# A change to a kernel

A Trainium2 kernel in raw Bass. Each change is traced through the code before it is run; then its result is given, and at the end why.

## The inputs

From the reference program:

~~~python
D_MODEL = 1024
BATCH = 1
SEQ = 256
DEPTH = 2
EPS = 1e-6
ROPE_THETA = 10000.0
D_FF = 2816
GDN_HEADS = 4
GDN_DK = 128
GDN_DV = 128
GDN_CONV = 4
GDN_CHUNK = 64
RET_HEADS = 4
RET_DK = 64
RET_DV = 128
RET_CHUNK = 64
DIL_HEADS = 4
DIL_DH = 128
DIL_PATTERNS = ((128, 1), (512, 4), (2048, 16))
DIFF_HEADS = 4
DIFF_DK = 64
DIFF_DV = 128
Q_BLOCK = 128
GDN_QK_W = GDN_HEADS * GDN_DK
GDN_V_W = GDN_HEADS * GDN_DV
GDN_CONV_W = 2 * GDN_QK_W + GDN_V_W
RET_QK_W = RET_HEADS * RET_DK
RET_V_W = RET_HEADS * RET_DV
IN0_SPLITS = (GDN_CONV_W, GDN_V_W, GDN_HEADS, GDN_HEADS, RET_QK_W, RET_QK_W, RET_V_W, RET_V_W)
IN0_W = sum(IN0_SPLITS)
MIX0_W = GDN_V_W + RET_V_W
DIL_W = DIL_HEADS * DIL_DH
DIFF_QK_W = DIFF_HEADS * 2 * DIFF_DK
DIFF_V_W = DIFF_HEADS * DIFF_DV
IN1_SPLITS = (DIL_W, DIL_W, DIL_W, DIFF_QK_W, DIFF_QK_W, DIFF_V_W)
IN1_W = sum(IN1_SPLITS)
MIX1_W = DIL_W + DIFF_V_W
MEM_LEN = 256
GROUP_WIDTH = D_MODEL // 2
D_MIX = 3 * GROUP_WIDTH
MOBA_HEAD_DIM = 64
def setup_inputs(seed=0):
    out = dict(first_inputs(seed))
    for name, value in second_inputs(seed + 1).items():
        if name != "x":
            out[name + "_2"] = value
    return out
def setup_inputs(seed=0):
    import zlib
    import numpy as np
    out = dict(_drawn_inputs(seed))
    spreads = {}
    factors = {'l0_ffn1_norm': 3.757,
     'l0_gdn_norm': 5.034,
     'l0_ffn2_norm': 6.21,
     'l1_ffn1_norm': 6.699,
     'l1_mix_norm': 3.939,
     'l1_lambda_q1': 5.287,
     'l1_lambda_k1': 7.792,
     'l1_lambda_q2': 4.146,
     'l1_lambda_k2': 7.163,
     'l1_diff_norm': 6.354,
     'l1_ffn2_norm': 8.0,
     'norm_g_2': 4.076,
     'moba_q_norm_2': 8.0,
     'moba_k_norm_2': 8.0,
     'hgrn_lb_logits_2': 3.26,
     'hgrn_o_norm_2': 6.318,
     'mem_norm_g_2': 8.0,
     'mem_q_norm_2': 8.0,
     'mem_k_norm_2': 8.0}
    for name, (base, spread) in spreads.items():
        noise = np.random.default_rng([zlib.crc32(name.encode()), seed]).standard_normal(out[name].shape)
        drawn = base * np.exp(spread * noise) if base else spread * noise
        out[name] = jnp.asarray(drawn.astype(out[name].dtype))
    for name, factor in factors.items():
        out[name] = (out[name] * factor).astype(out[name].dtype)
    return out
~~~

## The kernel

This version passes the check below. Parts that the changes do not touch are left out, as marked.

~~~python
import math
from contextlib import ExitStack
import numpy as np
import concourse.bass as bass
from concourse import mybir
F32 = mybir.dt.float32
F32R = mybir.dt.float32r
I32 = mybir.dt.int32
U32 = mybir.dt.uint32
ALU = mybir.AluOpType
ACT = mybir.ActivationFunctionType
AX = mybir.AxisListType.X
P = 128
SEQ = 256
TILES = SEQ // P
D = 1024
DC = D // P
# ... lines 18 to 22 left out
SLOTS = 3
# ... lines 24 to 29 left out
COUNTS = [("ffn0", 3 * UPS), ("in0", 14), ("out0", 4), ("ffn1", 3 * UPS), ("ffn2", 3 * UPS),
          ("in1", 12), ("out1", 4), ("ffn3", 3 * UPS), ("mem0", 4), ("in2_0", 20), ("out2_0", 6),
          ("mem1", 4), ("in2_1", 20), ("out2_1", 6)]
BASE = {}
PANELS = 0
for _name, _n in COUNTS:
    BASE[_name] = PANELS
    PANELS += _n
N_OF = dict(COUNTS)
# ... lines 39 to 53 left out
def tables():
# ... lines 55 to 59 left out
    def swap(n, half, signs=True, width=None):
# ... lines 61 to 66 left out
    def rope(dim):
# ... lines 68 to 82 left out
    cos64, sin64 = rope(64)
# ... lines 84 to 91 left out
    half = 8
# ... lines 93 to 118 left out
TABLE_W = max(t.shape[1] for t in TABLES[1:])
RESIDUALS = {"mix0": "ffn0", "ffn1": "out0", "ffn2": "ffn1", "mix1": "ffn2", "ffn3": "out1", "final": "ffn3",
# ... lines 121 to 127 stand in the diff
    return [[(engine, kind, (units[r - lag],)) for engine, kind, lag in steps if 0 <= r - lag < len(units)]
            for r in range(len(units) + max(lag for _, _, lag in steps))]
def lagged(steps, units):
    return sum(rounds(steps, units), [])
def merge(*chains):
    return [sum((c[i] for c in chains if i < len(c)), []) for i in range(max(map(len, chains)))]
def weave(chain, pieces, places):
    out, rest = [], []
    pieces = sorted(zip(places, range(len(pieces)), pieces))
# ... lines 137 to 157 left out
NORM_COLS = [("pe", "cn_sum", 1), ("act", "cn_sq", 0), ("act", "cn_rstd", 1), ("dve", "cn_use", 1)]
# ... lines 159 to 162 left out
ROPE = [("pe", "swap", 0), ("dve", "rope", 0)]
# ... lines 164 to 179 left out
    before = RESIDUALS.get(tag)
# ... lines 181 to 191 left out
    before = RESIDUALS.get(tag, "")
# ... lines 193 to 195 left out
def panel_steps(name, extra=None, start=0, stop=None):
    return sum(panel_list(name, extra, start, stop), [])
# ... lines 198 to 235 left out
def delta_rounds():
# ... lines 237 to 241 left out
    out += [both(("pe", "kk"), ("dve", "a_low")) + [("act", "silu", ("in0", 9)), ("act", "logs", ())],
# ... lines 243 to 245 left out
    doubling = [both(("pe", "turn_m"), ("act", "t_rows"), ("pool", "corner", 0))]
    for s in range(3):
# ... lines 248 to 263 stand in the diff
        out += [[], [("act", "f_ln2", (l,)), ("dve", "f_log2", (l,))]]
    out += [[("act", "k_gate", (l,)), ("dve", "cum_f", (l,))], [("pe", "diagonal", (l,)), ("dve", "diagonal_in", (l,))]]
# ... lines 266 to 295 left out
def late_splits(name):
    n = BASE[name] + N_OF[name]
    return splits(n + 1, n + 2)
# ... lines 299 to 309 left out
    return sum((columns(tag, b) for b in range(PAIRS)), [])
def scaled(tag):
    return sum(([("dve", "norm_x", (tag, b))] + columns(tag, b) for b in range(PAIRS)), [])
def order():
# ... lines 314 to 324 left out
    for p, (product, evacuate, *late) in enumerate(panel_list("in0", None, 0, 6)):
        out.append(("pe", "ab_mm", ()) if p == 1 else product)
        if p == 0:
            out += [("pe", "norm_sum", ("mix0",)), ("act", "rstd", ("mix0",))]
        his, los = [[x for x in late if x[0] == e] for e in ("act", "dve")]
        out += [evacuate] + his + [("act", "tap", (p,))]
        if p == 1:
            out += [("pe", "rstd_rows", ("mix0",)), ("dve", "rstd_cols", ("mix0",)), ("dve", "ab_scale", ()), ("act", "ab_exp", ()),
                    ("dve", "ab", ()), ("act", "softplus", ()), ("dve", "g", ())]
# ... lines 334 to 341 stand in the diff
    out += first[1:] + second[1:] + [("pe", "lam_sum", ()), ("pe", "rstd_rows", ("mix1",)), ("dve", "rstd_cols", ("mix1",))]
    out += others[0] + [("dve", "ropes_scaled", ()), ("act", "lam_exp", ()), ("dve", "lam", ())] + others[1]
    load, *stats = mem_norm(0)
    out += [s for s in stats if s[1] != "turn_x"]
    out += weave(rounds(ROPE, [("r64b", g) for g in (0, 2, 1, 3)]), panel_list("in1", None, 4, 8), range(4))
    ropes = [[(e, k, (("r128", g),)) for g in pair for e, k, _ in ROPE] for pair in ((0, 2), (1, 3))]
    heads = rounds(SCORES_FIRST, [("dif", h) for h in range(4)] + [("dil", h) for h in range(4)])
    pair = lambda *steps: [(e, k, (("fo", g),)) for e, k in steps for g in (0, 1)]
# ... lines 350 to 378 left out
            out += panel_steps("out2_1")
    for t in range(TILES):
        for half in range(2):
# ... lines 382 to 391 left out
def at(engine, kind, *args):
    return COUNT_AT[engine, kind, args]
def build(nc, x_in, mem_in, pos_in, panels, gains, small_in, tab0, tab1, tab2, tab3, out):
    with ExitStack() as ctx:
# ... lines 396 to 403 left out
        act_two = sb("act_two", [P, 12, 2, SEQ], F32R)
        act_hi, act_lo = act_two[:, :, 0], act_two[:, :, 1]
        g_two = sb("g_two", [P, 4, 2, SEQ], F32R)
        pair = sb("pair", [P, 2048])
# ... lines 408 to 412 left out
        table = sb("table", [P, TABLE_W])
# ... lines 414 to 418 left out
        ps = ctx.enter_context(nc.psum_tensor("ps", [P, 8, 512], F32))
# ... lines 420 to 426 left out
        def tab(s, name):
            a, n = PLACES[s][name]
            return table[:, a:a + n]
# ... lines 430 to 432 left out
        def region(a, *shape):
            n = int(np.prod(shape))
            v = work[:, a:a + n]
            if len(shape) == 2:
                return v.rearrange("p (a b) -> p a b", a=shape[0])
            if len(shape) == 3:
                return v.rearrange("p (a b c) -> p a b c", a=shape[0], b=shape[1])
            return v
        def grid(ap, a):
            return ap.rearrange("p (a b) -> p a b", a=a)
# ... lines 443 to 451 left out
        rqk = region(7216, 4, SEQ)
# ... lines 453 to 462 left out
        m_mat = region(14384, TILES, 4, P)
        v_beta = region(0, TILES, 4, P)
# ... lines 465 to 471 stand in the diff
        dv = region(3072, TILES, 512)
        dqk = region(7168, 8, SEQ)
# ... lines 474 to 498 left out
        half_mean, rstd, sumsq = stat[:, 0:2], stat[:, 2:4], stat[:, 98:102]
# ... lines 500 to 510 left out
        pe_done, act_done, dve_done, pool_done = (done[e] for e in ("pe", "act", "dve", "pool"))
        act_chain, dve_chain = sem("act_chain"), sem("dve_chain")
        panel_loaded = [sem(f"panel_loaded_{i}") for i in range(SLOTS)]
        panel_hi, panel_lo, panel_used = sem("panel_hi"), sem("panel_lo"), sem("panel_used")
# ... lines 515 to 517 left out
        first_hi, first_lo = sem("first_hi"), sem("first_lo")
# ... lines 519 to 522 left out
        loads = ["gains", "const"] + [a[0] for e, k, a in ORDER if k == "load"]
        loaded = {n: sem(f"loaded_{n}") for n in loads}
        stored = sem("stored")
        bank_ready = sem("bank_ready")
        def evac(name, k):
# ... lines 528 to 534 stand in the diff
            ropes["r64b", g] = (dqk[:, 2 * g:2 * g + 2], tab(2, "swap64"), tab(2, "cos64"), tab(2, "sin64"), 6 + g // 2,
                                evac("in1", g))
            for l in range(2):
                unit_ = ((f"mq{l}", f"mk{l}")[g // 2], g % 2)
                ropes[unit_] = (mo_qk[:, 2 * g:2 * g + 2], tab(3, "swapp"), cos_a, sin_a, 2 + g // 2, ("dve", "cn_use", unit_))
        rope_list = [a for e, k, a in ORDER if k == "swap"]
# ... lines 541 to 589 left out
        def score_bank(unit, m, back=False):
# ... lines 591 to 621 left out
                dest[f"in2_{l}", 6 + k] = (blocks(mo_qk, k), "cols", ACT.Copy)
        for k in range(6):
# ... lines 624 to 637 stand in the diff
        def blocks_again(k):
            return g_two[:, 0:4] if k == 2 else act_two[:, 8:12]
# ... lines 640 to 652 stand in the diff
            return ps[:, (0 if tag == "ffn0" else 4) + b]
        def rows_of(tag):
            return mem0_rows if tag == "mem0" else xn_rows
        def column_of(tag, c):
            if tag == "ffn0" or tag.startswith("mem"):
                return turned(tag, c // 2)[:, SEQ * (c % 2):SEQ * (c % 2) + SEQ], ("pe", "turn_x", tag, c // 2)
# ... lines 659 to 677 left out
        def of(j, const, step):
            return const if j is None else j * step + const
        def steps(engine, handlers):
            for e, kind, args in ORDER:
                if e == engine:
                    handlers[kind](*args)
        def delta_bank(t, i):
            return (0, 1, 2, 6, 7, 3)[3 * t + i]
        def out_block(l, b):
            first = (FIRST_SLOT[f"pre{l}"] + (b if b < 4 else b - 4)) % 12
# ... lines 688 to 700 left out
        def _(sp):
# ... lines 702 to 709 left out
            def load_panel(n):
                if n >= SLOTS:
                    sp.wait_ge(panel_lo, n - SLOTS + 1)
                s, (kind, i, b) = n % SLOTS, part_of(n)
                if kind in ("early", "late"):
                    a = 0 if kind == "early" else D // 2
                    for m in range(2):
                        to = raw[:, s, 1024 * m:1024 * m + 1024].rearrange("p (c d) -> p c d", c=2)
                        low = panels[b + 6 * i + 3 * m + 4].rearrange("p (c d) -> p c d", c=2)
# ... lines 719 to 724 stand in the diff
        @block.gpsimd
        def _(pool):
            def load(tag):
                if tag == "tab1":
                    pool.wait_ge(panel_used, 2)
# ... lines 730 to 736 left out
            def corner(s, t):
                pool.wait_ge(dve_done, at("dve", "base16", t))
                pool.wait_ge(pe_done, at("pe", "double_y", s - 1, t) if s else at("pe", "pow4", t))
                nc.gpsimd.tensor_tensor(pw_n[:, t], a_low[:, t], spread(tab(1, ("e16", "e32", "e64")[s]), 4), ALU.mult).then_inc(pool_done, 1)
# ... lines 741 to 747 left out
            def add(tag, b):
                pool.wait_ge(act_done, at("act", "sq", tag, b))
                if b > 1:
                    pool.wait_ge(pool_done, at("pool", "add", tag, b - 1))
                nc.gpsimd.tensor_tensor(pair[:, 0:512], pair[:, 0:512], pair[:, 512 * b:512 * b + 512], ALU.add).then_inc(pool_done, 1)
            def store(t, half):
# ... lines 754 to 760 left out
        def _(pe):
# ... lines 762 to 777 left out
            def up(slot, bank, form, n, j=None, step=0, parts=(0, 1), slots=range(DC)):
                pe.wait_ge(panel_lo, of(j, n + 1, step))
# ... lines 780 to 782 left out
                if parts[-1] == 1:
                    ins.then_inc(panel_used, 1)
            def up_by_column(slot, bank, form, n, tag):
                pe.wait_ge(panel_lo, n + 1)
                if tag.startswith("mem"):
                    pe.wait_ge(dve_done, at("dve", "x_lo", tag, 7 if tag == "mem0" else 3))
# ... lines 789 to 792 left out
                ins.then_inc(panel_used, 1)
            def up_two(slot, bank, n, j=None, step=0, slots=range(DC), tag=None, columns=range(DC)):
                if n > 1:
                    pe.wait_ge(panel_lo, of(j, n + 1, step))
                for c in columns:
                    if n < 2 and c % 2 == 0:
                        pe.wait_ge(first_lo if c < DC - 2 else panel_lo, 3 * n + c // 2 + 1 if c < DC - 2 else n + 1)
                    if tag:
                        pe.wait_ge(dve_done, at("dve", "x_lo", tag, c))
                    w = [weight(slot, c, P * half, P, UPW) for half in (0, 1)]
                    for half in (0, 1):
                        pe.matmul(grid(ps[:, bank + half], 2), w[half][0], act_two[:, slots[c]], start=c == 0, stop=False)
                    for half in (0, 1):
# ... lines 806 to 821 stand in the diff
                    for half in range(2):
                        for c in range(2):
                            l = [a[:, c, P * t:P * t + P] for a in parts]
                            ins = three(ps[:, 2 * t + half], l, weight(slot, c, 512 * half, 512, D),
                                        first and c == 0, last and c == 1)
                        if last and (t, half) != (TILES - 1, 1):
                            ins.then_inc(bank_ready, 1)
                ins.then_inc(panel_used, 1)
            def gate_first(f, b):
# ... lines 831 to 835 left out
            def down_half(f, p, upper, g, quarters, first, last):
                n = BASE[f"ffn{f}"] + p
                for d in range(4):
                    bank = 4 * upper + d
# ... lines 840 to 851 left out
            def ffn(f):
                b, c = BASE[f"ffn{f}"], f * UPS
                for p in range(2, FFN_LOOP):
                    kind, i = FFN_PARTS[p]
                    if kind == "gate":
                        if gate_bank(f, i - 1) == 4:
                            pe.wait_ge(gate_added, c + i)
# ... lines 859 to 866 stand in the diff
                            pe.wait_ge(dve_done, at("dve", "keep_x", PAIRS - 1))
                        pe.wait_ge(panel_lo, b + p + 1)
                        pe.wait_ge(gate_ready, c + 2 * i + 2)
                        down_half(f, p, 0, [blocks_of(2 * i), blocks_of(2 * i + 1)], range(4), i == 0, False).then_inc(panel_used, 1)
            def up_first(f):
                n = BASE[f"ffn{f}"] + 1
                up_two(n % SLOTS, up_bank(f, 0), n, slots=[slot_of(f"ffn{f}", i) for i in range(DC)])
            def ffn_down(f, p):
                kind, i = FFN_PARTS[p]
                c = f * UPS
                pe.wait_ge(panel_lo, BASE[f"ffn{f}"] + p + 1)
                if kind == "both":
                    pe.wait_ge(gate_ready, c + UPS)
                    down_half(f, p, 0, [blocks_of(UPS - 1)], (0, 2), False, True)
                    down_half(f, p, 1, [blocks_of(UPS - 1)], (1, 3), False, False).then_inc(panel_used, 1)
                else:
                    g = [blocks_of(2 * i), blocks_of(2 * i + 1)]
                    if i in AGAIN.values():
# ... lines 885 to 907 stand in the diff
                    tag = {"in0": "mix0", "in1": "mix1", "in2_0": "pre0", "in2_1": "pre1"}.get(name, name)
                    if k >= 2:
                        e, *read = evac(name, k - 2)
                        pe.wait_ge(done[e], at(e, *read))
                    elif name.startswith("in2"):
                        pe.wait_ge(act_done, at("act", "evacuate", "mem" + name[-1], k + 2))
                    if k:
                        up(n % SLOTS, bank_of(name, k), dest[name, k][1], n, parts=parts, slots=[slot_of(tag, i) for i in range(DC)])
                    else:
# ... lines 917 to 922 stand in the diff
                n = len(GAINS)
                for c in range(DC):
                    ins = pe.transpose(ps[:, 7, n * c:n * c + n], gain_rows[:, P * c:P * c + P], ident[0:n, 0:n])
                ins.then_inc(pe_done, 1)
            def turn_x(tag, b):
# ... lines 928 to 931 left out
                if tag == "mem0":
                    pe.wait_ge(dve_done, at("dve", "residual", "ffn3", b // 2))
                if tag == "mem1":
                    pe.wait_ge(dve_done, at("dve", "gate_out", ("matt0", 1)))
# ... lines 936 to 940 left out
            def turn_back(b):
                if b < 2:
                    pe.wait_ge(act_done, at("act", "cn_rstd", ("sq1", b)))
# ... lines 944 to 950 left out
            def norm_sum(tag):
                pe.wait_ge(pool_done, at("pool", "add", tag, PAIRS - 1))
# ... lines 953 to 956 left out
                pe.matmul(o, cst("ones"), pair[:, SEQ:2 * SEQ], start=False, stop=True).then_inc(pe_done, 1)
            def rstd_rows(tag):
                pe.wait_ge(act_done, at("act", "rstd", tag))
# ... lines 960 to 962 left out
            def ab_mm():
                n = BASE["in0"] + 1
                pe.wait_ge(dve_done, at("dve", "residual", "ffn0", 3))
                pe.wait_ge(dve_done, at("dve", "wab_lo"))
                pe.wait_ge(panel_lo, n + 1)
# ... lines 968 to 972 left out
                used.then_inc(panel_used, 1)
# ... lines 974 to 993 left out
            def turn_k():
# ... lines 995 to 1027 left out
            def double_y(s, t):
# ... lines 1029 to 1032 left out
                else:
                    pe.wait_ge(dve_done, at("dve", "doubled", s - 1, t))
                heads(ps[:, delta_bank(t, 0)], lambda h: pw_n[:, t, h], lambda h: m_mat[:, t, h]).then_inc(pe_done, 1)
            def double(s, t):
# ... lines 1037 to 1041 left out
            def u(t):
                if t == 0:
                    pe.wait_ge(dve_done, at("dve", "doubled", 2, 1))
                else:
                    pe.wait_ge(dve_done, at("dve", "v_less"))
                heads(ps[:, t], lambda h: m_mat[:, t, h], lambda h: v_beta[:, t, h]).then_inc(pe_done, 1)
            def state_mm():
                pe.wait_ge(act_done, at("act", "v_new", 0))
                heads(ps[:, 0], lambda h: k_dec[:, h], lambda h: v_new[:, 0, h]).then_inc(pe_done, 1)
            def from_state():
                pe.wait_ge(act_done, at("act", "state_copy"))
                heads(ps[:, 1], lambda h: qk[:, 4 + h, tok(1)], lambda h: state[:, h]).then_inc(pe_done, 1)
            def delta_out(g):
                pe.wait_ge(act_done, at("act", "v_new", 1))
                pe.wait_ge(dve_done, at("dve", "q_decayed"))
# ... lines 1057 to 1062 left out
            def ret_scores(h):
                pe.wait_ge(dve_done, at("dve", "rope", ("r64", 1)))
                if h >= 2:
                    pe.wait_ge(dve_done, at("dve", "ret_decay", h - 2))
                r = slice(64 * (h % 2), 64 * (h % 2) + 64)
                q, k = rqk[r, h // 2], rqk[r, 2 + h // 2]
                pe.matmul(ps[:, 2 + h % 2, 0:SEQ], k[:, 0:P], q, start=True, stop=True)
                pe.matmul(ps[:, 2 + h % 2, SEQ:384], k[:, P:SEQ], q[:, P:SEQ], start=True, stop=True).then_inc(pe_done, 1)
            def weighted(o, v0, v1, first, second, full=False):
                pe.matmul(o, v0, first, start=True, stop=False, skip_group_check=True)
# ... lines 1073 to 1080 stand in the diff
                if rope_index[unit] >= 2:
                    pe.wait_ge(dve_done, at("dve", "rope", rope_list[rope_index[unit] - 2][0]))
                for t_ in ("tab1", "tab2", "tab3"):
                    if unit[0] in {"tab1": ("r64",), "tab2": ("r128", "r64b"), "tab3": ("mq0", "mk0", "mq1", "mk1")}[t_]:
# ... lines 1085 to 1090 stand in the diff
                pe.wait_ge(act_done, at("act", "cn_sq", unit))
                if unit[0] in ("mq0", "mq1") and unit[1] == 0:
                    pe.wait_ge(dve_done, at("dve", "level_in", int(unit[0][2]), 7))
                if unit[0] == "fo":
                    pe.wait_ge(dve_done, at("dve", "mask_max", ("dil", 3)))
                if unit[0][:2] == "sq":
                    pe.wait_ge(act_done, at("act", "evacuate", "in2_" + unit[0][2], 18 + unit[1]))
                pe.matmul(ps[:, bank], ones, sq[norm_index[unit] % 2], start=True, stop=True).then_inc(pe_done, 1)
            def scores(unit):
# ... lines 1100 to 1102 left out
                if unit[0].startswith("moba") and unit[1] < 2:
                    pe.wait_ge(act_done, at("act", "cn_rstd", ("ho" + unit[0][4], 1)))
# ... lines 1105 to 1107 left out
                for m, (q, k) in enumerate(maps):
                    bank = ps[:, score_bank(unit, m)]
# ... lines 1110 to 1113 left out
            def turn_p(unit):
# ... lines 1115 to 1118 left out
                p, bank = probs[:, i % 2, 0], ps[:, 2 + i % 2]
# ... lines 1120 to 1128 left out
            def attend(unit):
# ... lines 1130 to 1132 left out
                if unit in (("dil", 0), ("dil", 2)):
                    pe.wait_ge(act_done, at("act", "evacuate", "in1", 11))
                if unit[0].startswith("moba") and unit[1] == 0:
                    pe.wait_ge(dve_done, at("dve", "cn_use", ("ho" + unit[0][4:], 1)))
                    pe.wait_ge(act_done, at("act", "evacuate", "in2_" + unit[0][4:], 19))
                if unit[0].startswith("matt") and unit[1] == 0:
                    pe.wait_ge(dve_done, at("dve", "gate_out", ("moba" + unit[0][4:], 1)))
# ... lines 1140 to 1161 left out
            def hgrn_out(l, g):
                pe.wait_ge(dve_done, at("dve", "level_in", l, 7))
                for i in range(2):
                    h, o = 2 * g + i, ps[:, 6 + g, SEQ * i:SEQ * i + SEQ]
                    v0, v1 = ih[:, 0, P * h:P * h + P], ih[:, 1, P * h:P * h + P]
                    pe.matmul(o[:, 0:P], v0, h_s[:, 0, h], start=True, stop=True)
# ... lines 1168 to 1174 stand in the diff
                         "from_state": from_state, "delta_out": delta_out, "ret_scores": ret_scores, "ret_out": ret_out,
                         "swap": swap, "cn_sum": cn_sum, "scores": scores, "turn_p": turn_p, "attend": attend,
                         "lam_sum": lam_sum, "diagonal": diagonal, "level": level, "hgrn_out": hgrn_out})
        @block.scalar
        def _(act):
# ... lines 1180 to 1184 left out
            def split_hi(n, j=None, step_=0):
                s = n % SLOTS
                act.wait_ge(panel_loaded[s], 16 * loads_of(n))
                if n >= SLOTS:
                    act.wait_ge(panel_used, of(j, n - SLOTS + 1, step_))
                nc.scalar.activation(w_hi[:, s], raw[:, s], ACT.Copy).then_inc(panel_hi, 1)
            def half_hi(n, part):
                s, h = n % SLOTS, PANEL // 2
                if part == 0:
                    act.wait_ge(panel_loaded[s], 16 * loads_of(n))
                    act.wait_ge(panel_used, n - SLOTS + 1)
                c = slice(h * part, h * part + h)
                nc.scalar.activation(w_hi[:, s, c], raw[:, s, c], ACT.Copy).then_inc(panel_hi if part else upper_hi, 1)
            def first_hi_(n, b):
                c = slice(QUARTER * b, QUARTER * b + QUARTER)
                act.wait_ge(first_loaded[n][b], 16)
                nc.scalar.activation(w_hi[:, n, c], raw[:, n, c], ACT.Copy).then_inc(first_hi if b < PAIRS - 1 else panel_hi, 1)
            def ffn(f):
# ... lines 1203 to 1210 left out
            def again_hi(f, k):
                p = next(p for p, part in enumerate(FFN_PARTS) if AGAIN.get(part) == k)
                act.wait_ge(panel_used, BASE[f"ffn{f}"] + p + 1)
# ... lines 1214 to 1225 left out
            def row_rstd(tag, t):
                step(nc.scalar.activation(rstd[:, t:t + 1], sumsq[:, 2 * t + 1:2 * t + 2], ACT.Ln, bias=half_mean[:, t:t + 1],
                                          scale=1 / D))
                nc.scalar.activation(rstd[:, t:t + 1], rstd[:, t:t + 1], ACT.Exp, scale=-0.5).then_inc(act_done, 1)
# ... lines 1230 to 1257 left out
            def evacuate(name, k):
# ... lines 1259 to 1329 left out
            def state_copy():
                act.wait_ge(pe_done, at("pe", "state"))
                copy_back(state, 0)
            def cn_sq(unit):
# ... lines 1334 to 1339 left out
            def cn_rstd(unit):
                _, _, inv, _, _, _, _, bank, _ = norms[unit]
# ... lines 1342 to 1403 left out
        def _(dve):
# ... lines 1405 to 1412 left out
            def finish(ins):
                finished[0] += 1
                ins.then_inc(dve_done, 1)
                dve.wait_ge(dve_done, finished[0])
            finished = [0]
            def half_lo(n, part):
# ... lines 1419 to 1427 left out
            def first_lo_(n, b):
                c = slice(QUARTER * b, QUARTER * b + QUARTER)
                if b < PAIRS - 1:
                    dve.wait_ge(first_hi, (PAIRS - 1) * n + b + 1)
                else:
                    dve.wait_ge(panel_hi, n + 1)
                tt(w_lo[:, n, c], raw[:, n, c], w_hi[:, n, c].bitcast(F32), ALU.subtract).then_inc(first_lo if b < PAIRS - 1 else panel_lo, 1)
            def split_lo(n, j=None, step_=0):
                s = n % SLOTS
                dve.wait_ge(panel_hi, of(j, n + 1, step_))
                tt(w_lo[:, s], raw[:, s], w_hi[:, s].bitcast(F32), ALU.subtract).then_inc(panel_lo, 1)
            def ffn(f):
                b, c = BASE[f"ffn{f}"], f * UPS
                for p in range(FFN_LOOP):
                    kind, i = FFN_PARTS[p]
                    if kind == "gate":
                        a = gate_bank(f, i)
                        dve.wait_ge(panel_used, b + p + 1)
                        nc.vector.tensor_reduce(grid(gate_x, 2), ps[:, a:a + 2].rearrange("p b (k n) -> p b n k", k=2), AX, ALU.add).then_inc(gate_added, 1)
                        if i == 0:
                            dve.wait_ge(act_done, at("act", "rstd", f"ffn{f}"))
# ... lines 1449 to 1453 left out
                    elif kind == "up":
                        a = up_bank(f, i)
                        dve.wait_ge(panel_used, b + p + 1)
                        nc.vector.tensor_reduce(grid(up_x, 2), ps[:, a:a + 2].rearrange("p b (k n) -> p b n k", k=2), AX, ALU.add).then_inc(up_added, 1)
# ... lines 1458 to 1477 left out
            def gain_cols():
                dve.wait_ge(pe_done, at("pe", "turn_gains"))
                finish(nc.vector.tensor_copy(gain_c[:], grid(ps[:, 7, 0:DC * len(GAINS)], DC)))
            def keep_x(b):
                dve.wait_ge(act_done, at("act", "sq", "ffn0", b))
                finish(nc.vector.tensor_copy(x[:, 2 * b:2 * b + 2], grid(ps[:, b], 2)))
            def residual(name, b):
                if b < PAIRS - 1:
                    dve.wait_ge(bank_ready, 3 * DOWNS.index(name) + b + 1)
                else:
                    dve.wait_ge(panel_used, BASE[name] + N_OF[name])
                c = slice(2 * b, 2 * b + 2)
                if name.startswith("ffn"):
# ... lines 1491 to 1497 stand in the diff
                else:
                    dve.wait_ge(panel_used, BASE["out2_1"] + N_OF["out2_1"])
                c = slice(512 * half, 512 * half + 512)
                finish(tt(x_rows[:, t, c], ps[:, 2 * t + half], x_rows[:, t, c], ALU.add))
            def scale(tag, t):
                dve.wait_ge(act_done, at("act", "row_rstd", "mem0", t))
                dve.wait_ge(loaded[tag], 16)
                finish(ts(rows_of(tag)[:, t], rows_of(tag)[:, t], rstd[:, t:t + 1], None, ALU.mult))
            def final_x(c):
                dve.wait_ge(act_done, at("act", "rstd", "final"))
                finish(stt(x[:, c], x[:, c], gain_col("final", c), r_b[:], ALU.mult, ALU.mult))
            def norm_x(tag, b):
                dve.wait_ge(act_done, at("act", "rstd", tag))
# ... lines 1511 to 1514 left out
            def ropes_scaled():
                dve.wait_ge(loaded["tab2"], 16)
# ... lines 1517 to 1520 left out
            def x_lo(tag, c):
                src, _ = column_of(tag, c)
                dve.wait_ge(act_done, at("act", "x_hi", tag, c | 1 if tag == "ffn0" or tag.startswith("mem") else c))
                s = slot_of(tag, c)
                finish(stt(act_lo[:, s], src, gain_col(tag, c), act_hi[:, s].bitcast(F32), ALU.mult, ALU.subtract))
            def evacuate(name, k):
                to, _, _ = dest[name, k]
                dve.wait_ge(panel_used, BASE[name] + k + 1)
                dve.wait_ge(act_done, at("act", "rstd", "mix0"))
# ... lines 1530 to 1567 left out
            def q_decayed():
# ... lines 1569 to 1572 left out
            def k_decayed():
                dve.wait_ge(pe_done, at("pe", "turn_k"))
# ... lines 1575 to 1602 left out
            def doubled(s, t):
                dve.wait_ge(pe_done, at("pe", "double", s, t))
# ... lines 1605 to 1607 left out
            def v_less():
                dve.wait_ge(pe_done, at("pe", "from_state"))
                tmp = grid(xn[:, 0:512], 4)
                step(tt(tmp, grid(ps[:, 1], 4), along(bge[:, 0:4], P), ALU.mult))
                finish(tt(v_beta[:, 1], v_beta[:, 1], tmp, ALU.subtract))
# ... lines 1613 to 1619 stand in the diff
                if unit[0][0] == "m":
                    dve.wait_ge(act_done, at("act", "sines"))
                tmp = grid(xn[:, 512:1024], 2)
                step(tt(tmp, grid(ps[:, bank], 2), spread(sin, 2), ALU.mult))
# ... lines 1624 to 1628 left out
            def cn_use(unit):
                src, _, _, k, to, gate, b, _, _ = norms[unit]
                dve.wait_ge(act_done, at("act", "cn_rstd", unit))
# ... lines 1632 to 1639 left out
            def gate_out(unit):
                gate, bank, last = gates[unit]
                dve.wait_ge(pe_done, at("pe", "attend", last))
# ... lines 1643 to 1784 left out
def kernel(**inputs):
# ... lines 1786 to 1790 left out
    def down(w, order=None):
        return [w[2 * P * r:2 * P * (r + 1)].reshape(2, P, D).transpose(1, 0, 2).reshape(P, PANEL)
                for r in order or range(w.shape[0] // (2 * P))]
    def ffn(name):
# ... lines 1795 to 1842 left out
~~~

## The check

Each version is built for the chip and then run in the instruction-level simulator with its race detector on. The run must end, and the outputs must be finite and agree with the reference within bounds. A version can fail by a data race, a semaphore race, a deadlock, NaN or inf, wrong values, a read of memory that it has not written, or a refusal by the build. The simulator fills memory that was never written with NaN and refuses most reads of bytes that still belong to an earlier tile.

## Change 1, to the kernel above

~~~diff
--- before.py
+++ after.py
@@ -121,7 +121,7 @@
              "pre1": "out2_0", "end": "out2_1"}
 DOWNS = list(RESIDUALS.values())
 LATE = {name: (BASE[name] + N_OF[name] + SLOTS - 1, min(BASE[name] + N_OF[name] + SLOTS, PANELS)) for name in DOWNS}
-UNCOUNTED = {"half", "half_hi", "half_lo", "gate_first", "up_first", "first_hi", "first_lo", "ffn_down", "logs", "split_hi", "split_lo", "ffn", "panel", "load", "store"}
+UNCOUNTED = {"out_part", "half", "half_hi", "half_lo", "gate_first", "up_first", "first_hi", "first_lo", "ffn_down", "logs", "split_hi", "split_lo", "ffn", "panel", "load", "store"}
 PAIRS = DC // 2
 FIRST_SLOT = {"mem0": 0, "pre0": 8, "mem1": 4, "pre1": 0}
 def rounds(steps, units):
@@ -248,16 +248,25 @@
         doubling += [both(("pe", "double_y", s), ("act", "y", s)),
                      both(("pe", "double", s), ("dve", "doubled", s), *([("pool", "corner", s + 1)] if s < 2 else []))]
     beside = [[("pe", "turn_v", (0,)), ("pe", "turn_v", (1,)), ("dve", "v_beta", (0,)), ("dve", "v_beta", (1,))],
-              [("dve", "q_decayed", ()), ("pe", "turn_k", ()), ("dve", "k_decayed", ())]]
-    return out + merge(doubling, beside)
-def delta_end():
-    return [[("pe", "u", (0,)), ("act", "v_new", (0,))], [("pe", "state", ()), ("act", "state_copy", ())],
-            [("pe", "from_state", ()), ("dve", "v_less", ())], [("pe", "u", (1,)), ("act", "v_new", (1,))],
-            [("pe", "delta_out", (0,))]] + merge([[("pe", "delta_out", (1,))]], rounds(NORM_COLS, [("do", 0), ("do", 1)]))
-def retention_rounds():
-    return (rounds(ROPE, [("r64", 0), ("r64", 1)])
-            + rounds([("pe", "ret_out", 1), ("pe", "ret_scores", 0), ("dve", "ret_decay", 0)], [0, 1, 2, 3])
-            + rounds(NORM_COLS, [("ro", 0), ("ro", 1)]))
+              [("pe", "turn_k", ()), ("dve", "k_decayed", ()), ("pe", "swap", (("r64", 0),)), ("dve", "rope", (("r64", 0),))],
+              [("pe", "swap", (("r64", 1),)), ("dve", "q_decayed", ()), ("dve", "rope", (("r64", 1),))],
+              [(e, k, (h,)) for h in (0, 1) for e, k in (("pe", "ret_scores"), ("dve", "ret_decay"))],
+              [(e, k, (h,)) for h in (2, 3) for e, k in (("pe", "ret_scores"), ("dve", "ret_decay"))]]
+    return out + merge(doubling[:-2], beside)
+def delta_tail():
+    o = BASE["out0"]
+    pe = [("double_y", 2, 0), ("double_y", 2, 1), ("double", 2, 0), ("double", 2, 1), ("ret_out", 0), ("ret_out", 1), ("u", 0),
+          ("cn_sum", ("ro", 0)), ("state",), ("ret_out", 2), ("from_state",), ("ret_out", 3), ("u", 1), ("cn_sum", ("ro", 1)),
+          ("delta_out", 0), ("delta_out", 1), ("out_part", "out0", 0, 0, 2), ("cn_sum", ("do", 0)), ("out_part", "out0", 0, 2, 4),
+          ("cn_sum", ("do", 1)), ("out_part", "out0", 0, 4, 8), ("panel", "out0", 1), ("panel", "out0", 2), ("panel", "out0", 3)]
+    act = [("y", 2, 0), ("y", 2, 1), ("evacuate", "in0", 13), ("half_hi", o + 1, 0), ("half_hi", o + 1, 1), ("cn_sq", ("ro", 0)), ("v_new", 0),
+           ("cn_rstd", ("ro", 0)), ("state_copy",), ("half_hi", o + 2, 0), ("cn_sq", ("ro", 1)), ("v_new", 1), ("cn_rstd", ("ro", 1)),
+           ("half_hi", o + 2, 1), ("cn_sq", ("do", 0)), ("cn_sq", ("do", 1)), ("cn_rstd", ("do", 0)), ("cn_rstd", ("do", 1)),
+           ("split_hi", o + 3), ("split_hi", o + 4), ("split_hi", o + 5)]
+    dve = [("doubled", 2, 0), ("doubled", 2, 1), ("half_lo", o + 1, 0), ("half_lo", o + 1, 1), ("v_less",), ("cn_use", ("ro", 0)),
+           ("cn_use", ("ro", 1)), ("half_lo", o + 2, 0), ("half_lo", o + 2, 1), ("cn_use", ("do", 0)), ("cn_use", ("do", 1)),
+           ("split_lo", o + 3), ("split_lo", o + 4)]
+    return [(e, k, tuple(a)) for e, steps in (("pe", pe), ("act", act), ("dve", dve)) for k, *a in steps]
 def hgrn_rounds(l):
     out = [[("dve", "f_abs", (l,)), ("act", "f_ln", (l,))], [("dve", "f_log", (l,))]]
     if l:
@@ -334,8 +343,8 @@
         out += [("dve", "conv", (p - 1,))][:p] + ([("act", "conv_silu", (p - 2,))] if p > 1 else []) + los
     conv_end = [[], [], [("dve", "conv", (5,)), ("act", "conv_silu", (4,)), ("act", "conv_silu", (5,)), ("act", "logs", ())]]
     out += weave(conv_end + delta_rounds()[1:], halves(panel_list("in0", None, 6)), BESIDE_0)
-    out += sum(merge(delta_end(), retention_rounds()), []) + late_splits("in0")
-    out += [("pool", "load", ("tab2",)), ("pool", "load", ("mem0",))] + panel_steps("out0")
+    out.remove(("act", "evacuate", ("in0", 13)))
+    out += delta_tail() + [("pool", "load", ("tab2",)), ("pool", "load", ("mem0",))]
     out += ffn_steps(1) + ffn_tail(1, "ffn2") + ffn_steps(2) + ffn_tail(2, "mix1") + norm_steps("mix1") + [("dve", "lam_mul", ())]
     first, second, *others = panel_list("in1", None, 0, 4)
     out += first[:1] + [("pe", "half", ("in1", 1, 0)), ("pe", "norm_sum", ("mix1",)), ("act", "rstd", ("mix1",)), ("pe", "half", ("in1", 1, 1))]
@@ -465,7 +474,7 @@
         v_new = region(1024, TILES, 4, P)
         state = region(2048, 4, P)
         k_dec = region(2560, 4, P)
-        ret_p = region(12336, 4, 384)
+        ret_p = [region(5168, 384), region(5552, 384), pair[:, 512:896], pair[:, 1536:1920]]
         g_kept = region(12336, 6, 512)
         cqk = region(0, 8, SEQ)
         cv = region(2048, TILES, 512)
@@ -528,7 +537,7 @@
             return ("dve" if (name, k) in EVACUATED_BY_DVE else "act", "evacuate", name, k)
         ropes = {}
         for g in range(2):
-            ropes["r64", g] = (rqk[:, 2 * g:2 * g + 2], tab(1, "swap64"), tab(1, "cos64"), tab(1, "sin64"), 2 + g, evac("in0", 13))
+            ropes["r64", g] = (rqk[:, 2 * g:2 * g + 2], tab(1, "swap64"), tab(1, "cos64"), tab(1, "sin64"), 3 - g, evac("in0", 11))
         for g in range(4):
             ropes["r128", g] = (cqk[:, 2 * g:2 * g + 2], tab(2, "swap128"), tab(2, "cos128"), tab(2, "sin128"), 6 + g // 2,
                                 evac("in1", 4 + g))
@@ -624,14 +633,14 @@
             for l in range(2):
                 dest[f"in2_{l}", 10 + k] = (blocks(z2, k), "cols", ACT.Copy)
         def sum_bank(tag):
-            return 0 if tag.startswith("ffn") and tag != "ffn2" else 7
+            return 0 if tag in ("ffn0", "ffn3") else 7
         def part_of(n):
             name = next(m for m, k in COUNTS if BASE[m] <= n < BASE[m] + k)
             return (*FFN_PARTS[n - BASE[name]], BASE[name]) if name.startswith("ffn") else (None, 0, BASE[name])
         def loads_of(n):
             return sum(2 if part_of(m)[0] in ("early", "late") else 1 for m in range(n % SLOTS, n + 1, SLOTS))
         def gate_bank(f, i):
-            return 0 if (f, i) == (2, 0) else 4
+            return 0 if f in (1, 2) and i == 0 else 4
         def blocks_of(i):
             a = 8 + 2 * i if i < 2 else 4
             return act_two[:, a:a + 2] if i in (0, 1, UPS - 1) else g_two[:, 2 * (i % 2):2 * (i % 2) + 2]
@@ -640,13 +649,13 @@
         def g_of(i):
             return g_kept[:, i - 2] if 2 <= i < 8 else pair[:, 1024:1536]
         def up_bank(f, i):
-            return 2 if (f, i) == (2, 0) else 6
+            return 2 if f in (1, 2) and i == 0 else 6
         def rb(n):
             return spread(r_b[:], n)
         def gain_col(tag, c):
             return gain_c[:, c, GAINS.index(tag):GAINS.index(tag) + 1]
         def slot_of(tag, c):
-            return (FIRST_SLOT.get(tag, 0) + c) % 12
+            return (c + 4) % DC if tag == "ffn1" else (FIRST_SLOT.get(tag, 0) + c) % 12
         def turned(tag, b):
             if tag == "mem0":
                 return ps[:, b]
@@ -719,6 +728,8 @@
                         sp.dma_start(to, low[:, :, a:a + D // 2]).then_inc(panel_loaded[s], 16)
                 else:
                     source = {"gate": b + 3 * i - 1 if i else b, "up": b + 3 * i if i else b + 1, "both": b + 3 * UPS - 1, None: n}[kind]
+                    if b == BASE["out0"]:
+                        source = b + (n - b + 2) % 4
                     sp.dma_start(raw[:, s], panels[source]).then_inc(panel_loaded[s], 16)
             for n in range(2, PANELS):
                 load_panel(n)
@@ -806,16 +817,17 @@
                         ins = pe.matmul(ps[:, bank + half, 0:SEQ], w[half][1], act_hi[:, slots[c]], start=False, stop=c == DC - 1)
                 if columns[-1] == DC - 1:
                     ins.then_inc(panel_used, 1)
-            def down(slot, parts, first, last, n, j=None, step=0):
-                pe.wait_ge(panel_lo, of(j, n + 1, step))
-                for d in range(DC):
+            def down(slot, parts, first, last, n, bank=0, pieces=range(DC)):
+                pe.wait_ge(panel_lo, n + 1)
+                for d in pieces:
                     for c in range(2):
-                        o = ps[:, d // 2, SEQ * (d % 2):SEQ * (d % 2) + SEQ]
+                        o = ps[:, bank + d // 2, SEQ * (d % 2):SEQ * (d % 2) + SEQ]
                         ins = three(o, weight(slot, c, P * d, P, D), [a[:, c, :] for a in parts],
                                     first and c == 0 and d % 2 == 0, last and c == 1, True)
                     if last and d % 2 and d < DC - 1:
                         ins.then_inc(bank_ready, 1)
-                ins.then_inc(panel_used, 1)
+                if pieces[-1] == DC - 1:
+                    ins.then_inc(panel_used, 1)
             def down_rows(slot, parts, first, last, n):
                 pe.wait_ge(panel_lo, n + 1)
                 for t in range(TILES):
@@ -859,8 +871,8 @@
                         gate_or_up(f, i, 4, p)
                     elif kind == "up":
                         pe.wait_ge(up_added, c + i)
-                        if (f, i) == (2, 1):
-                            pe.wait_ge(act_done, at("act", "rstd", "ffn2"))
+                        if f in (1, 2) and i == 1:
+                            pe.wait_ge(act_done, at("act", "rstd", f"ffn{f}"))
                         gate_or_up(f, i, 6, p)
                     else:
                         if (f, i) == (0, 0):
@@ -885,23 +897,24 @@
                         pe.wait_ge(dve_done, at("dve", "again_lo", f, i))
                         g = [blocks_again(i)[:, 0:2], blocks_again(i)[:, 2:4]]
                     down_half(f, p, 1, g, range(4), i == 0, p == len(FFN_PARTS) - 1).then_inc(panel_used, 1)
-            def panel(name, k, parts=(0, 1)):
+            def panel(name, k, parts=(0, 1), pieces=range(DC)):
                 n = BASE[name] + k
                 if name.startswith("out"):
-                    last = {("out0", 0): ("cn_use", ("do", 1)), ("out0", 2): ("cn_use", ("ro", 1)), ("out1", 0): ("cn_use", ("fo", 1)), ("out1", 2): ("gate_out", ("dil", 1))}
+                    last = {("out0", 0): ("cn_use", ("ro", 1)), ("out0", 2): ("cn_use", ("do", 1)), ("out1", 0): ("cn_use", ("fo", 1)), ("out1", 2): ("gate_out", ("dil", 1))}
                     for l in range(2):
                         last.update({(f"out2_{l}", 0): ("cn_use", (f"ho{l}", 1)), (f"out2_{l}", 2): ("y_lo", l, 2),
                                      (f"out2_{l}", 4): ("y_lo", l, 10)})
                     if (name, k) in last:
                         pe.wait_ge(dve_done, at("dve", *last[name, k]))
-                    if (name, k) == ("out0", 0):
-                        pe.wait_ge(act_done, at("act", "cn_rstd", ("ro", 1)))
                     if name in ("out0", "out1"):
-                        b = {"out0": 2 * k, "out1": 2 * k + 4}[name]
+                        b = {"out0": (2 * k + 4) % 8, "out1": 2 * k + 4}[name]
                     else:
                         b = ((2 * k + 8) % 12 + FIRST_SLOT["pre" + name[-1]]) % 12
                     parts = (act_hi[:, b:b + 2], act_lo[:, b:b + 2])
-                    (down_rows if name == "out2_1" else down)(n % SLOTS, parts, k == 0, k == N_OF[name] - 1, n)
+                    if name == "out2_1":
+                        down_rows(n % SLOTS, parts, k == 0, k == N_OF[name] - 1, n)
+                    else:
+                        down(n % SLOTS, parts, k == 0, k == N_OF[name] - 1, n, 2 if name == "out0" else 0, pieces)
                 else:
                     if (name, k) in (("in0", 0), ("in0", 1), ("in1", 0), ("in1", 1), ("mem0", 0), ("mem0", 1)):
                         pe.wait_ge(dve_done, at("dve", "residual", {"in0": "ffn0", "in1": "ffn2", "mem0": "ffn3"}[name], 2))
@@ -917,6 +930,8 @@
                         up_by_column(n % SLOTS, bank_of(name, k), dest[name, k][1], n, tag)
             def half_panel(name, k, half):
                 panel(name, k, (half,))
+            def out_part(name, k, a, b):
+                panel(name, k, pieces=range(a, b))
             def turn_gains():
                 pe.wait_ge(loaded["const"], 16)
                 pe.wait_ge(loaded["gains"], 16)
@@ -1073,8 +1088,9 @@
                 return pe.matmul(o if full else o[:, P:SEQ], v1, second, start=False, stop=True, skip_group_check=True)
             def ret_out(h):
                 pe.wait_ge(dve_done, at("dve", "ret_decay", h))
+                pe.wait_ge(act_done, at("act", "evacuate", "in0", 13))
                 weighted(ps[:, 4 + h // 2, SEQ * (h % 2):SEQ * (h % 2) + SEQ], rv[:, 0, P * h:P * h + P], rv[:, 1, P * h:P * h + P],
-                         ret_p[:, h, 0:SEQ], ret_p[:, h, SEQ:384]).then_inc(pe_done, 1)
+                         ret_p[h][:, 0:SEQ], ret_p[h][:, SEQ:384]).then_inc(pe_done, 1)
             def swap(unit):
                 values, matrix, _, _, bank, ready = ropes[unit]
                 pe.wait_ge(done[ready[0]], at(*ready))
@@ -1085,6 +1101,8 @@
                         pe.wait_ge(loaded[t_], 16)
                 if unit[0] == "r64b":
                     pe.wait_ge(dve_done, at("dve", "ropes_scaled"))
+                if unit[0] == "r64":
+                    pe.wait_ge(dve_done, at("dve", "k_decayed") if unit[1] else at("dve", "v_beta", 1))
                 pe.matmul(ps[:, bank], matrix, values, start=True, stop=True).then_inc(pe_done, 1)
             def cn_sum(unit):
                 src, ones, _, _, _, _, _, bank, _ = norms[unit]
@@ -1168,7 +1186,7 @@
                     pe.matmul(o[:, P:SEQ], v0, h_s01[:, h], start=True, stop=False)
                     ins = pe.matmul(o[:, P:SEQ], v1, h_s[:, 1, h], start=False, stop=True)
                 ins.then_inc(pe_done, 1)
-            steps("pe", {"ffn": ffn, "up_first": up_first, "ffn_down": ffn_down, "panel": panel, "half": half_panel, "gate_first": gate_first, "turn_gains": turn_gains, "turn_x": turn_x,
+            steps("pe", {"ffn": ffn, "up_first": up_first, "ffn_down": ffn_down, "panel": panel, "half": half_panel, "out_part": out_part, "gate_first": gate_first, "turn_gains": turn_gains, "turn_x": turn_x,
                          "turn_back": turn_back, "norm_sum": norm_sum, "rstd_rows": rstd_rows, "ab_mm": ab_mm, "cumsum": cumsum, "turn_v": turn_v,
                          "turn_k": turn_k, "kk": kk, "turn_a": turn_a, "pow2": pow2, "pow4": pow4, "pow8": pow8, "pow16": pow16,
                          "turn_m": turn_m, "kq": kq, "double_y": double_y, "double": double, "u": u, "state": state_mm,
@@ -1491,7 +1509,7 @@
                     step(stt(x[:, c], ps[:, c, 0:SEQ], 0.5, x[:, c], ALU.mult, ALU.add))
                     finish(stt(x[:, c], ps[:, c, SEQ:2 * SEQ], 0.5, x[:, c], ALU.mult, ALU.add))
                 else:
-                    finish(tt(x[:, c], grid(ps[:, b], 2), x[:, c], ALU.add))
+                    finish(tt(x[:, c], grid(ps[:, (2 if name == "out0" else 0) + b], 2), x[:, c], ALU.add))
             def last_rows(t, half):
                 if (t, half) != (TILES - 1, 1):
                     dve.wait_ge(bank_ready, 3 * DOWNS.index("out2_1") + 2 * t + half + 1)
@@ -1613,7 +1631,7 @@
             def ret_decay(h):
                 dve.wait_ge(pe_done, at("pe", "ret_scores", h))
                 a, _ = PLACES[1]["ret"]
-                finish(tt(ret_p[:, h], ps[:, 2 + h % 2, 0:384], table[:, a + 384 * h:a + 384 * h + 384], ALU.mult))
+                finish(tt(ret_p[h], ps[:, 2 + h % 2, 0:384], table[:, a + 384 * h:a + 384 * h + 384], ALU.mult))
             def rope(unit):
                 values, _, cos, sin, bank, _ = ropes[unit]
                 dve.wait_ge(pe_done, at("pe", "swap", unit))
~~~

### Trace

**Step 1. Hunks in order.**
- `UNCOUNTED` gains `out_part`.
- `delta_rounds` drops the last two doubling rounds and takes in `swap`/`rope` of r64 and `ret_scores`/`ret_decay`. `delta_tail` replaces `delta_end` and `retention_rounds`, and lists the last doubling, the output norms, the out0 panels and the splits.
- `order`: `evacuate in0 13` is moved; `late_splits("in0")` and `panel_steps("out0")` go.
- `ret_p` becomes four pieces: work 5168..5936 and pair 512..896, 1536..1920.
- r64 swap banks become 3 - g, ready on in0 11.
- `sum_bank` of ffn1 becomes 7; `gate_bank`/`up_bank` of (1, 0) become 0 and 2.
- `slot_of("ffn1", c)` is (c + 4) % 8.
- The out0 load order rotates by two.
- `down` gains `bank` and `pieces`; out0 uses banks 2..5.
- `ffn` waits for rstd for f = 1 too. `panel` gets new waits and slots. `ret_out`, `swap`, `residual` and `ret_decay` follow the moves.

**Step 2. Rotation of out0.** `source = b + (n - b + 2) % 4` gives 2, 3, 0, 1. The operand slots `(2 * k + 4) % 8` are 4, 6, 0, 2. Slots 4..7 carry ro and 0..3 carry do, matching `("out0", 0): ("cn_use", ("ro", 1))` and `("out0", 2): ("cn_use", ("do", 1))`. Weights and activations permute together, so the sum is unchanged.

**Step 3. `out_part` and `down`.** Pieces 0..1 write bank 2, 2..3 bank 3, 4..7 banks 4 and 5. Each bank's first matmul is at even d with `first and c == 0`, so the start flag lands once per bank. `if pieces[-1] == DC - 1` increments `panel_used` only in the third part, so once per panel. `bank_ready` is raised only when `last`, at d = 1, 3, 5: three per panel set, as `3 * DOWNS.index(name) + b + 1` expects. `residual` adds the same offset of 2.

**Step 4. Do out0 banks collide with what is live?** `ret_out` fills banks 4 and 5 (`4 + h // 2`); out0 k = 0 waits for `cn_use ro 1`, and `cn_use` itself waits for `cn_rstd` of its unit, so the removed `cn_rstd` wait is implied. Banks 2 and 3 held ret_scores; `ret_out` waits for `ret_decay`, earlier on PE. `u`, `state` and `from_state` use 0 and 1. The banks of `delta_out` and of the do sums are in left-out lines. A do sum in bank 2 or 3 would clash with a part just written; nothing printed puts it there.

**Step 5. r64 swaps beside the doubling.** `delta_bank` gives t = 0 banks 0, 1, 2 and t = 1 banks 6, 7, 3. `double_y` writes banks 0 and 6. The bank of `double` is not printed. Swap g = 0 uses bank 3 after `v_beta 1`; g = 1 uses bank 2 after `k_decayed`. `ret_scores(0)` waits for `rope ("r64", 1)`; rope 0 finishes earlier on the same queue because `finish` waits for each result, so banks 2 and 3 are both read out. `ret_scores(2)` waits for `ret_decay(0)`, and 3 for 1.

**Step 6. Is rqk written by in0 11?** The input columns are 1536, 512, 8, 256, 256, 512, 512, so 14 panels, with rq and rk possible well before 12, but the panel order is left out. `ret_out` now waits for `evacuate in0 13` itself, which covers its v operand if ACT writes it, and banks 4, 5 for panel 13. Not decidable further.

**Step 7. Queue order in the tail.** PE: `double_y(2, t)` waits `doubled(1, t)`, already listed. ACT `y` follows, then PE `double`, then DVE `doubled`. ACT `evacuate in0 13` needs panel 13, earlier on PE. `half_hi(o + 1)` waits `panel_used` of o - 1, met by in0 12; `half_hi(o + 2)` needs o, met by in0 13. `cn_sq ro 0` needs `ret_out`, which precedes `u 0` on PE. `v_new 0`, `state`, `state_copy`, `from_state`, `v_less`, `u 1`, `v_new 1`, `delta_out` run forward. DVE places `v_less` before `cn_use ro 0`; `v_less` needs only `from_state`, whose predecessors on PE need `cn_sq ro 0` and `state_copy`, neither waiting on those later DVE steps. No cycle shows.

**Step 8. Splits after out0.** `split_hi(o + 3)` needs k = 0 done, `o + 4` k = 1, `o + 5` k = 2. Panel k = 1 needs lo of o + 1, k = 2 of o + 2, k = 3 of o + 3; all listed. The DVE list stops at `o + 4` while ACT goes to `o + 5`. Is one `panel_lo` increment missing? `up_first(1)` has n = o + 5 and waits `panel_lo` n + 1. `LATE["out0"]` starts at o + 6. The lines around `before = RESIDUALS.get(tag)`, which open the ffn1 norm, are left out and may place that lo after the residuals, so this stays open.

**Step 9. `half_lo` counts.** `half_hi(part 0)` increments `upper_hi`; the matching count in `half_lo` is left out. The in0 halves run up to the panels before, so o + 1 and o + 2 continue the sequence.

**Step 10. `ret_p` in pair.** Pieces at 512..896 and 1536..1920 are each 384 wide, and the slices 0:256 and 256:384 are in range. They are written after `norm_sum mix0` read pair. ffn1's squares come after out0, hence after `ret_out`. Where `sq` lies is not shown; the gaps 0..512 and 1024..1536 fit two of them.

**Step 11. tab1 against the tab2 load.** `corner(2, t)` reads tab1 on Pool, and `ret_decay 3` may now finish beside it, whereas it formerly came near the end. The load's wait for tab2 is left out. Were it `ret_decay 3` alone, nothing would order the corner's read before the DMA write, since program order on Pool is not completion order. Not visible, so only a risk.

**Step 12. ffn1 slots and banks.** `up_first` passes `slot_of(f"ffn{f}", i)`. The body of `gate_or_up` is left out; default `slots=range(DC)` there would pair weights with the wrong chunk. The explicit argument in `up_first` suggests slots are already passed. The last blocks (slots 4..5) are written after all gate and up products, so the permutation does not matter. Gate 0 uses banks 0, 1 and up 0 uses banks 2, 3; the x columns depend on the out0 residuals, which emptied 2..5. The norm sum in bank 7 is guarded before up i = 1 by `at("act", "rstd", f"ffn{f}")`.

**Step 13. Weighing.** No printed line gives a certain fault. Open points, by how early they would strike: the table reload ordering, the missing-looking lo of o + 5, and the slots in `gate_or_up`. The riskiest new access is out0 in banks 2..5 beside the norms, closed by the wait for `cn_use ro 1`. The forecast is a pass, with a hang as the leading alternative.

Verdict before the run: it passes the check (chance of passing: 62 in 100).

### Result

The version passed the check. It also gave the right result on a Trainium2 chip.

## Why change 1 passed

A near version failed with a data race:

~~~text
RaceCondition: Single-core race (core 0)
WRITE(act_two) without proper synchronization with prior op READ(act_two) which is PE instruction #2231, but this WRITE is only synchronized with PE instructions through #2210.
Prior Instruction I-3188 :  PE Matmult out=[dt.float32@ps_set+2816:[[4096, 128], [1, 256]]] in=[dt.float32r@act_two_set+1024:[[6144, 128], [1, 256]], dt.float32r@w_lo_set+4992:[[6144, 128], [1, 128]]] start_tensor_calc=False stop_tensor_calc=False tile_size=(128, 128) tile_position=(0, 0) 
[cut]
~~~

From that version to this one:

~~~diff
--- before.py
+++ after.py
@@ -656,5 +656,5 @@
             return gain_c[:, c, GAINS.index(tag):GAINS.index(tag) + 1]
         def slot_of(tag, c):
-            return (FIRST_SLOT.get(tag, 0) + c) % 12
+            return (c + 4) % DC if tag == "ffn1" else (FIRST_SLOT.get(tag, 0) + c) % 12
         def turned(tag, b):
             if tag == "mem0":
~~~

The near version broke at the reuse of `act_two` slots between out0 and ffn1. Out0 now reads slot pairs in the order 4, 6, 0, 2 (`b = {"out0": (2 * k + 4) % 8`), so its last panel, k = 3, reads slots 2 and 3 until d = 7. `residual` for b below 3 waits only for `bank_ready`, raised inside that panel after d = 1, 3 and 5.

With ffn1 chunk c in slot c, chunk 2 needs only residual 1, hence d = 3, while d = 4 to 7 still read slot 2. The message shows this: `act_two_set+1024` is slot 2's high half (512 elements per slot), and `ps_set+2816` is bank 5 plus 256, which is d = 7 with base bank 2. The distance 2231 - 2210 = 21 likely fits d = 4 to 6 (18 matmuls, three per c) and the third of d = 7. The message does not name the writer; it is likely ffn1's `x_hi` for chunk 2.

`return (c + 4) % DC if tag == "ffn1"` puts chunks 0 to 3 in slots 4 to 7 and chunks 4, 5 in slots 0, 1, all read by earlier panels. Chunks 6, 7 take slots 2, 3 after residual 3, which waits for `panel_used`. TensorE matmuls complete in program order by the Trainium skill's tensor engine page. The old kernel's order 0, 2, 4, 6 matched slot c likewise.

The trace in hindsight. The pass was forecast without reaching the deciding point: step 12 treated the slot permutation as weight pairing and block writes, and never asked whether ffn1 overwrites slots that out0's last panel still reads. Step 13 named banks 2..5 as the riskiest access instead.



The result settles, for this run, step 8's open lo of o + 5, step 11's tab2 reload, and step 12's slots in `gate_or_up`: none of them fails. Steps 4, 6, 8, 9, 10, 11 and 12 rested partly on left-out lines; step 9's continued sequence and step 12's "suggests slots are already passed" were guesses.

To carry over. When a product's panels are reordered and its output is released bank by bank, check that the next stage's early chunks do not go into operand slots that the last panel still reads.
